# A change to a kernel

A Trainium2 kernel in raw Bass. Each change is traced through the code before it is run; then its result is given, and at the end why.

## The inputs

From the reference program:

~~~python
D_MODEL = 1024
BATCH = 1
SEQ = 128
DEPTH = 2
DEC_BATCH = 1
DEC_SEQ = 1024
PAST_LEN = 128
GRID_W = 64
CHUNK = 64
Q_BLOCK = 128
CONV_W = 3
EPS = 1e-6
GDN_HEADS = 4
GDN_DK = 128
GDN_DV = 128
GDN_WIDTH = GDN_HEADS * GDN_DV
N_HEADS = 8
KV_HEADS = 2
HEAD_DIM = 64
GROUP = N_HEADS // KV_HEADS
ATTN_WIDTH = N_HEADS * HEAD_DIM
KV_WIDTH = KV_HEADS * HEAD_DIM
ATTN_SCALE = HEAD_DIM ** -0.5
ROT_AXIS = HEAD_DIM // 2
ROPE_BASE = 10000.0
SSM_HEADS = 16
SSM_HEAD_DIM = 64
D_INNER = SSM_HEADS * SSM_HEAD_DIM
SSM_GROUPS = 2
SSM_STATE = 128
SSM_XBC = D_INNER + 2 * SSM_GROUPS * SSM_STATE
IN_SPLITS = (3 * GDN_WIDTH, GDN_WIDTH, 2 * GDN_HEADS, 2 * GDN_HEADS,
             ATTN_WIDTH, KV_WIDTH, KV_WIDTH, ATTN_WIDTH,
             SSM_XBC, D_INNER, 2 * SSM_HEADS,
             3 * D_MODEL)
IN_WIDTH = sum(IN_SPLITS)
kernel_name = 'hybrid_gdn_gqa_ssd_prefix_dit_step'
~~~

The reference program's inputs, by name, type and shape:

~~~text
x_prompt: float32 [1, 128, 1024]
x_sample: float32 [1, 1024, 1024]
cache_k: float32 [1, 2, 128, 2, 64]
cache_v: float32 [1, 2, 128, 2, 64]
state_gdn: float32 [1, 2, 2, 4, 128, 128]
state_ssm: float32 [1, 2, 2, 16, 64, 128]
c: float32 [1, 1024]
c_ctx: float32 [1024]
norm_w: float32 [2, 1024]
w_mod: float32 [2, 1024, 3072]
b_mod: float32 [2, 3072]
w_in: float32 [2, 1024, 9008]
gdn_conv_w: float32 [2, 3, 1536]
gdn_a_log: float32 [2, 2, 4]
gdn_dt_bias: float32 [2, 2, 4]
gdn_norm_w: float32 [2, 128]
attn_q_norm: float32 [2, 64]
attn_k_norm: float32 [2, 64]
ssm_conv_w: float32 [2, 3, 1536]
ssm_conv_b: float32 [2, 1536]
ssm_a_log: float32 [2, 2, 16]
ssm_dt_bias: float32 [2, 2, 16]
ssm_d: float32 [2, 16]
ssm_norm_w: float32 [2, 1024]
w_branch_a: float32 [2, 512, 1024]
w_branch_b: float32 [2, 512, 1024]
w_branch_c: float32 [2, 1024, 1024]
w_out: float32 [2, 1024, 1024]
final_norm_w: float32 [1024]
~~~

## The kernel

This version passes the check below. Parts that the changes do not touch are left out, as marked.

~~~python
from contextlib import ExitStack
import numpy as np
import concourse.bass as bass
from concourse import mybir
ALU = mybir.AluOpType
ACT = mybir.ActivationFunctionType
F32 = mybir.dt.float32
F32R = mybir.dt.float32r
AX_X = mybir.AxisListType.X
P = 128
DEPTH = 2
D_MODEL = 1024
# ... lines 13 to 88 left out
def backbone_kernel(nc, A, O, table, rope_table):
    with ExitStack() as ctx:
# ... lines 91 to 376 left out
        waits_held = sem("waits_held")
# ... lines 378 to 431 left out
        g_clear = sem("g_clear")
        beta_in = sem("beta_in")
# ... lines 434 to 477 left out
        ssm_prod = [sem(f"ssm_prod{i}") for i in range(2)]
# ... lines 479 to 481 left out
        g_mm = [sem(f"g_mm{i}") for i in range(2)]
        g_ev = [sem(f"g_ev{i}") for i in range(2)]
        g_r = [sem(f"g_r{i}") for i in range(2)]
        g_v = [sem(f"g_v{i}") for i in range(2)]
        g_qs = [sem(f"g_qs{i}") for i in range(2)]
        g_qv = [sem(f"g_qv{i}") for i in range(2)]
        g_xz = [sem(f"g_xz{i}") for i in range(2)]
        at_t = [sem(f"at_t{i}") for i in range(2)]
        at_c = [sem(f"at_c{i}") for i in range(2)]
        mod_in = [sem(f"mod_in{i}") for i in range(4)]
        scan_in = [[sem(f"scan_in{d}{i}") for i in range(2)] for d in range(2)]
        def barrier(e, l, k):
            e.sem_inc(waits_held, 1)
            e.drain().then_inc(phase_done, 1)
            e.wait_ge(phase_done, l * 5 * NPH + 5 * k)
            e.sem_inc(waits_held, 1)
        NEXT = DEPTH - 1
        def gate_done(l, r):
            return 5 + l * 14 + r + 1
        def next_done(l, g):
            return 5 + l * 14 + 5 + g + 1
        def rows_done(l, i):
            return 4 + l * 12 + i + 1
        def tiles(e, body):
            with e.Fori(0, NT // 2) as i:
                for p in range(2):
                    body(i * 2 + p, p, i)
            body(NT - 1, 0, NT // 2)
        def scan_tile(t, d):
            return NS if is_tile(t, NS) else t if d == 0 else (NS - 1) - t
        def states_before(l, t):
            return l * 17 + 8 + t + 1
        def turned_heads(p):
            return PSUM[:, 3072 * p:3072 * p + 768]
        def is_tile(t, u):
            return isinstance(t, int) and t == u
        def cols(t):
            return slice(t * P, t * P + P) if isinstance(t, int) else bass.ds(t * P, P)
        def one(c):
            return slice(c, c + 1) if isinstance(c, int) else bass.ds(c, 1)
        def nth(l, t, k, of):
            return (l * of + k) * NT + t
        def loaded(l, p, i, k):
            return ((l * 3 + k) * (5 - p) + i + 1) * 16
        def job_of(what, t):
            return JOBS.index((what, t))
        def squared_at(l, what, t):
            return (l * 4 + 2) * NT + SQUARES.index((what, t)) + 1
        def y_step(l, what, t):
            return l * 3 * NT + NT + Y_STEPS.index((what, t)) + 1
# ... lines 532 to 538 stand in the diff
                e.dma_start(u_raw[c * 32 + h:c * 32 + 32:GH, d].rearrange("t (j i) -> t j i", i=SOLVE),
                            gdn_tile_d[0:NS, at, 6 * d, h * P + c * SOLVE:h * P + c * SOLVE + SOLVE]).then_inc(beta_in, 16)
            e.dma_start(u_raw[32 * d + c:32 * d + 16:4, 2].rearrange("h (j i) -> h j i", i=SOLVE),
                        gdn_tile_d[NS, at, 6 * d].rearrange("j (h t) -> h j t", t=P)[:, :, at]).then_inc(beta_in, 16)
# ... lines 543 to 549 stand in the diff
            for d in range(2):
                e.dma_start(kq_t[d][t % 2][:], gdn_tile_d[tile_of(t, d), :, 3 * d + 1:3 * d + 3]).then_inc(kq_in[t % 2], 16)
# ... lines 552 to 558 stand in the diff
                    e.dma_start(gd[d]["XY"][t % 2][at, :, at], src.rearrange("h x (j i) -> j h x i", i=SOLVE)).then_inc(in_, 16)
        def slot(l, t, h):
            return l * (NS * AH + 1) + t * AH + h
        def stored_count(l, t):
            return (l * (5 - t % 2) + t // 2) * 16
        def tile_of(t, d):
            return t if d == 0 or t == NS else NS - 1 - t
        def made(l, t, what):
            inverse = ("T5", "X5", "Y5", "T6", "Y6")
            if what in inverse:
                if t == 0:
                    return l * 87 + 1 + inverse.index(what)
                t -= 1
            if t < NS - 1:
                return l * 87 + 5 + t * 10 + 1 + ("KS", "QS", "YR", "T5", "KV", "X5", "Y5", "T6", "QV", "Y6").index(what)
            if t == NS - 1:
                return l * 87 + 75 + 1 + ("KS", "QS", "YR", "T5", "X5", "Y5", "T6", "QV", "Y6").index(what)
            return l * 87 + 84 + 1 + ("YR", "KV", "QV").index(what)
        def turned(l, t, what):
            return l * 5 * NT + t * 5 + 1 + ("T5", "X5", "Y5", "T6", "Y6").index(what)
        def slot_of(d, p, k):
            return (av_t, kq_t)[k[0]][d][p][:, 1 - k[1] if d else k[1]]
        LOWER5 = ((slice(32, 64), slice(0, 32)), (slice(96, 128), slice(64, 96)))
        UPPER5 = tuple((c, r) for r, c in LOWER5)
        T5_AT = (LOWER5, UPPER5)
        Y5_AT = (UPPER5, LOWER5)
        X5_AT = (LOWER5[0], UPPER5[1])
        FIRST, SECOND = slice(0, 64), slice(64, 128)
        T6_AT = ((SECOND, FIRST), (FIRST, SECOND))
        Y6_AT = ((FIRST, SECOND), (SECOND, FIRST))
        def split_count(l, m):
            return l * (NG // 2) + m
        def load_group(sp, l, p, m, src):
            sp.wait_ge(w_ready[p], split_count(l, m) + 1)
            sp.dma_start(w_raw[p][:, 0:src.shape[1], 0:src.shape[2]], src).then_inc(w_loaded[p], 16)
        def split_in_place(dve, l, g):
            n, p = G_ATT + g, g % 2
            hi, (raw, lo) = (half_hi[p], half_lo[p]) if g < 8 else (full_hi[p], full_lo[p])
            dve.wait_ge(w_loaded[p], 16 * split_count(l, n // 2) + 16)
            dve.tensor_copy(hi[:], raw[:])
            dve.drain()
            dve.tensor_tensor(lo[:], raw[:], hi[:].bitcast(F32), ALU.subtract).then_inc(w_ready[p], 1)
        def split_group(dve, l, n, p, m, kt):
            dve.wait_ge(w_loaded[p], 16 * split_count(l, m) + 16)
            dve.wait_ge(acc_ready[1], l * NG + n + 1)
            dve.tensor_copy(w_hi[p][:, 0:kt], w_raw[p][:, 0:kt])
            dve.drain()
            dve.tensor_tensor(w_lo[p][:, 0:kt], w_raw[p][:, 0:kt], w_hi[p][:, 0:kt].bitcast(F32),
                              ALU.subtract).then_inc(w_ready[p], 1)
        def multiply_group(pe, l, n, p, m, kt, x_hi, x_lo):
# ... lines 609 to 623 left out
        def groups(e, base, count, body):
            with e.Fori(0, count // 2) as i:
# ... lines 626 to 628 left out
        def _(sp):
# ... lines 630 to 644 left out
            with sp.Fori(0, DEPTH) as l:
# ... lines 646 to 685 left out
                barrier(sp, l, 1)
# ... lines 687 to 690 left out
                sp.wait_ge(g_clear, l * 3 + 1)
                for c in range(4):
                    at = slice(c * SOLVE, (c + 1) * SOLVE)
                    sp.dma_start(beta_p[at, 0:2], betarow_d[:, 0:NS * GH, at].rearrange("d r j -> r d j")).then_inc(beta_in, 16)
                for d in range(2):
                    sp.dma_start(beta_p[32 * d:32 * d + 16, 2], betarow_d[d, NS * GH:].rearrange("h (c j) -> (h c) j", c=4)).then_inc(beta_in, 16)
# ... lines 697 to 702 left out
                barrier(sp, l, 2)
# ... lines 704 to 721 left out
                sp.dma_start(v_all[:, NT], A["cache_v"][0, l].rearrange("t g d -> t (g d)")).then_inc(x_in_sb, 16)
                sp.wait_ge(qk_done, l * NT + 9)
                sp.dma_start(O["cache_k"][0, l].rearrange("t g d -> t (g d)"), qk[0][:, AH:10].rearrange("p h d -> p (h d)")).then_inc(states_out, 16)
                sp.dma_start(O["cache_v"][0, l].rearrange("t g d -> t (g d)"), v_all[:, NS]).then_inc(states_out, 16)
                sp.wait_ge(states_out, l * 96 + 32)
                barrier(sp, l, 3)
                def zb_load(t):
                    sp.dma_start(z_b[:], proj_d[t, :, B_ZB:B_ZB + 4]).then_inc(zb_in, 16)
                def ob_store(t, p):
                    sp.wait_ge(gated, nth(l, t, 0, 3) + 1)
                    sp.dma_start(obz_d[:, :, cols(t)].rearrange("k p t -> p k t"), o_bz[p][:]).then_inc(ob_out[p], 16)
                zb_load(0)
                for t in range(NT):
                    ob_store(t, t % 2)
                    if t < NS:
                        zb_load(t + 1)
                barrier(sp, l, 4)
                def xin_load(t, p):
                    sp.dma_start(xin[p][:], proj_d[t, :, B_XBC:B_XBC + 12]).then_inc(tile_in[p], 16)
                def tokens_out(t):
                    sp.wait_ge(sp_xr, l * NT + t + 1)
                    for d in range(2):
                        if d:
                            sp.wait_ge(pool_made, l * 3 * NT + t + 1)
                        sp.dma_start(ssm_tok_d[d][t][:, 0:D_MODEL], x_rest[t % 2][d][:].rearrange("p h q -> p (h q)")).then_inc(tile_stored, 16)
                        sp.dma_start(ssm_tok_d[d][t][:, D_MODEL:1280], xt[t % 2][:, D_MODEL:1280]).then_inc(tile_stored, 16)
                xin_load(0, 0)
                xin_load(1, 1)
                sp.wait_ge(xy_done, l * 4 + 4)
                for d in range(2):
                    sp.dma_start(xy_d[d], xy_out[:, d]).then_inc(xy_stored, 16)
                    for h in range(GH):
                        sp.dma_start(xy_p_d[d, h::4], xy_out[32 * d + 4 * h:32 * d + 4 * h + 4, 2]).then_inc(xy_stored, 16)
                for d in range(2):
                    sp.dma_start(s_io[d][:], A["state_ssm"][0, l, d].rearrange("(b h) p n -> (h p) b n", h=2)).then_inc(state_in[d], 16)
                for t in range(NT):
                    tokens_out(t)
                    if t + 2 < NT:
                        xin_load(t + 2, t % 2)
                sp.wait_ge(tile_stored, (l + 1) * NT * 64)
                barrier(sp, l, 5)
                def ssm_loads(t, d):
                    tt = scan_tile(t, d)
                    if t != NS - 1:
                        sp.dma_start(xs[d][t % 2][:], ssm_tok_d[d][tt]).then_inc(scan_in[d][t % 2], 16)
                    if t != NS:
                        sp.dma_start(c_t[d][t % 2][:], proj_d[tt, :, B_XBC + 10:B_XBC + 12]).then_inc(scan_in[d][t % 2], 16)
                for t in range(NT):
                    for d in range(2):
                        if t >= 2:
# ... lines 772 to 787 stand in the diff
                    j, p, raw = g % 4, g % 2, (half_lo if g < 8 else full_lo)[g % 2][0]
                    src = A[name][l].rearrange("(k p) n -> p k n", p=P)[:, :, j * GW:(j + 1) * GW]
                    if g >= 2:
                        sp.wait_ge(acc_ready[1], acc_done(l, G_ATT + g - 2, 1))
                        sp.sem_inc(waits_held, 1)
                    sp.wait_ge(w_ready[p], split_count(l, (G_ATT + g) // 2) + 1)
                    sp.dma_start(raw[:], src).then_inc(w_loaded[p], 16)
                def wide_load(u):
                    blk, b, gate = u % 8, u % 2, branches[u // 8][2]
                    if u == 24:
                        sp.wait_ge(acc_ready[1], acc_done(l, G_SSM + 3, 1))
                        sp.sem_inc(waits_held, 1)
                    sp.wait_ge(wide_free[b], l * 16 + u // 2 + 1)
                    dst = wide_br[b] if u < 24 else wide[b]
                    if u < 24:
                        sp.dma_start(dst[:].rearrange("p (t n) -> p t n", n=P), proj_d[:, :, gate + blk].rearrange("t p n -> p t n")).then_inc(wide_in[b], 16)
                    else:
                        sp.dma_start(dst[:], x_d[blk]).then_inc(wide_in[b], 16)
                def zc_load(t):
                    sp.dma_start(z_c[t % 2][:], proj_d[t, :, B_ZC:B_ZC + KT]).then_inc(tile_in[t % 2], 16)
                def za_load(t):
                    sp.dma_start(z_a[t % 2][:], proj_d[t, :, B_ZA:B_ZA + 4]).then_inc(ain_in[t % 2], 16)
                def job_load(job):
                    what, t = job
                    if t + 2 < NT:
                        sp.wait_ge(gated, (l * 3 + 1) * NT + job_of(what, t) + 1)
                        (za_load if what == "o" else zc_load)(t + 2)
                for t in range(2, NT):
                    for d in range(2):
                        sp.wait_ge(g_mm[d], made(l, t - 2, "YR"))
                        sp.sem_inc(waits_held, 1)
                    inverse_loads(sp, t)
                    tile_loads(sp, t)
                    for d in range(2):
                        sp.wait_ge(g_mm[d], made(l, t - 2, "QV"))
                    kq_loads(sp, t)
                    if t == 2:
                        for p in range(2):
                            sp.wait_ge(ob_out[p], (l + 1) * (5 - p) * 16)
                            sp.sem_inc(waits_held, 1)
                        sp.dma_start(ob_raw[:], obz_d.rearrange("k p t -> p k t")).then_inc(zb_in, 16)
                for d in range(2):
                    sp.wait_ge(g_mm[d], made(l, NS - 1, "QV"))
                    sp.sem_inc(waits_held, 1)
                weights_load(0)
                weights_load(1)
                for t in range(2):
                    zc_load(t)
                    za_load(t)
                for d in range(2):
                    sp.wait_ge(state[d], (l + 1) * 17)
                    sp.dma_start(O["state_gdn"][0, l, d].rearrange("h k v -> k h v"), gd[d]["S"][:]).then_inc(states_out, 16)
                barrier(sp, l, 7)
# ... lines 841 to 859 left out
        def _(pe):
# ... lines 861 to 907 left out
            with pe.Fori(0, DEPTH) as l:
# ... lines 909 to 930 left out
                def gate_products(run):
# ... lines 932 to 936 left out
                    elif run == 4:
# ... lines 938 to 940 left out
                def decay_products(run):
# ... lines 942 to 946 left out
                    elif run == D_SUMS:
# ... lines 948 to 952 left out
                    elif run == D_ROWS:
# ... lines 954 to 962 left out
                    elif run == D_LAST:
# ... lines 964 to 978 left out
                barrier(pe, l, 1)
# ... lines 980 to 1001 left out
                barrier(pe, l, 2)
# ... lines 1003 to 1042 left out
                barrier(pe, l, 3)
# ... lines 1044 to 1084 left out
                for t in range(NS):
                    for h in range(AH):
# ... lines 1087 to 1090 left out
                        elif t + 1 < NS:
# ... lines 1092 to 1101 left out
                        elif h:
                            values(t, h - 1)
                        elif t:
# ... lines 1105 to 1121 left out
                barrier(pe, l, 4)
# ... lines 1123 to 1166 left out
                barrier(pe, l, 5)
                for d in range(2):
                    pe.wait_ge(state_in[d], l * 32 + 16)
                    for b in range(8):
                        last = pe.transpose(PSUM[:, d * 2048 + b * P:d * 2048 + (b + 1) * P], s_io[d][:, b], ident)
                    last.then_inc(ssm_prod[d], 1)
                def ssm_step(t, p, loads):
                    for d in range(2):
                        pe.wait_ge(scan_in[d][p], scan_loaded(l, p, loads))
                        pe.wait_ge(state[d], l * 17 + (t + 1))
                        for g in range(SG):
                            last = pe.matmul(bank(4 * d + g), c_t[d][p][:, g], s_ssm[d][:, g * 512:(g + 1) * 512], start=True, stop=True)
                        last.then_inc(ssm_prod[d], 1)
                        if is_tile(t, NS - 1):
                            continue
                        for g in range(SG):
                            last = pe.matmul(bank(4 * d + 2 + g), xs[d][p][:, 1024 + g * P:1024 + (g + 1) * P],
                                             xs[d][p][:, g * 512:(g + 1) * 512], start=True, stop=True)
                        last.then_inc(ssm_prod[d], 1)
                with pe.Fori(0, 3) as i:
                    for p in range(2):
                        ssm_step(i * 2 + p, p, i * 2 + 2)
                ssm_step(NS - 2, 0, 8)
                ssm_step(NS - 1, 1, 7)
                for d in range(2):
                    pe.wait_ge(scan_in[d][0], scan_loaded(l, 0, 9))
                    pe.sem_inc(waits_held, 1)
                    for b in range(8):
                        last = pe.matmul(bank(4 * d + 2, P, b * P), xs[d][0][:, b * P:(b + 1) * P],
                                         xs[d][0][:, 1024 + b // 4 * P:1024 + (b // 4 + 1) * P], start=True, stop=True)
                    last.then_inc(ssm_prod[d], 1)
                barrier(pe, l, 6)
                def products(d, n, lhs, rhs):
                    for h in range(GH):
                        last = pe.matmul(bank(n, P, h * P), lhs(h), rhs(h), start=True, stop=True)
                    last.then_inc(g_mm[d], 1)
                def operand(t, d, k):
                    return lambda h: slot_of(d, t % 2, k)[:, h * P:(h + 1) * P]
                def x_of(t, d):
                    return gd[d]["XY"][t % 2][:, 0::2]
                def y_of(t, d):
                    return gd[d]["XY"][t % 2][:, 1::2]
                def blocks(n, h, at, lhs, rhs):
                    for rs, cs in at:
                        width = cs.stop - cs.start
                        last = pe.matmul(bank(n, width, h * P + cs.start)[rs], lhs[:, rs], rhs[:, cs], start=True, stop=True)
                    return last
                def both(body):
                    for h in range(GH):
                        for d in range(2):
                            last = body(d, h)
                            if h == GH - 1:
# ... lines 1219 to 1229 stand in the diff
                            pe.wait_ge(g_qv[d], l * NT + t - 1)
                            pe.sem_inc(waits_held, 1)
                    both(lambda d, h: blocks(4 * d, h, T5_AT[d], operand(t, d, K_A)(h), x_of(t, d)[:, h]))
                def xy_five(t):
                    for d in range(2):
                        pe.wait_ge(g_ev[d], turned(l, t, "T5"))
                        pe.sem_inc(waits_held, 1)
                    both(lambda d, h: blocks(4 * d + 1, h, (X5_AT[d],), y_of(t, d)[:, h], gd[d]["T"][:, h]))
                    if t:
                        for d in range(2):
                            pe.wait_ge(g_qs[d], l * NT + t)
                            pe.sem_inc(waits_held, 1)
                    both(lambda d, h: blocks(4 * d + 2, h, Y5_AT[d], gd[d]["T"][:, h], y_of(t, d)[:, h]))
                def t_six(t):
                    for d in range(2):
                        if 0 < t < NS:
                            pe.wait_ge(state[d], states_before(l, t))
                        pe.wait_ge(g_ev[d], turned(l, t, "X5"))
                        pe.sem_inc(waits_held, 1)
                    both(lambda d, h: blocks(4 * d + 3, h, (T6_AT[d],), operand(t, d, K_A)(h), x_of(t, d)[:, h]))
                def y_six(t):
                    for d in range(2):
                        pe.wait_ge(g_ev[d], turned(l, t, "T6"))
                        pe.sem_inc(waits_held, 1)
                    both(lambda d, h: blocks(4 * d + 1, h, (Y6_AT[d],), gd[d]["T6"][:, h], y_of(t, d)[:, h]))
                t_five(0)
                xy_five(0)
                t_six(0)
                y_six(0)
                for t in range(NT):
                    n, p, more = l * NT + t, t % 2, t + 1 < NT
                    if more:
                        for d in range(2):
                            pe.wait_ge(state[d], states_before(l, t))
                            products(d, 4 * d + 3, lambda h: qk_t[d][p][:, 4 + h], lambda h: gd[d]["S"][:, h])
                        for d in range(2):
                            pe.wait_ge(g_ev[d], turned(l, t, "Y6"))
                            products(d, 4 * d + 2, lambda h: qk_t[d][p][:, h], lambda h: gd[d]["S"][:, h])
                    for d in range(2):
                        y = y_of(t, d)
                        if more:
                            pe.wait_ge(g_r[d], n + 1)
                            products(d, 4 * d + 1, lambda h: y[:, h], lambda h: gd[d]["R"][:, h])
                        else:
                            pe.wait_ge(g_ev[d], turned(l, t, "Y6"))
                            products(d, 4 * d + 1, lambda h: y[:, h], operand(t, d, K_V))
                    if more:
                        t_five(t + 1)
                    pe.wait_ge(kq_in[p], (l * (5 - p) + t // 2 + 1) * 32)
# ... lines 1279 to 1296 left out
                barrier(pe, l, 7)
# ... lines 1298 to 1406 left out
        def _(act):
# ... lines 1408 to 1422 left out
            with act.Fori(0, DEPTH) as l:
# ... lines 1424 to 1438 left out
                def decay_copies(run):
# ... lines 1440 to 1443 left out
                    elif run == D_ROWS:
# ... lines 1445 to 1452 left out
                    elif run == D_LAST:
# ... lines 1454 to 1456 left out
                for run, (kind, pairs, col, _) in enumerate(PROJ_RUNS):
                    def body(n, p, m, j, kind=kind, st=stored, cv=conv, tq=th):
                        for b in range(2):
# ... lines 1460 to 1467 left out
                            elif kind == "kv_small" and j == 1:
# ... lines 1469 to 1492 left out
                barrier(act, l, 1)
# ... lines 1494 to 1519 left out
                barrier(act, l, 2)
# ... lines 1521 to 1557 left out
                    if t >= 2:
                        stack_out(t - 2)
                    if t == NT:
                        high_parts(NT)
                stack_out(NT)
                barrier(act, l, 3)
                for t in range(NS):
                    for h in range(AH):
                        m, s = slot(l, t, h), h % 2
                        act.wait_ge(at_m, m + 1)
                        act.activation(prob[s][:], PSUM[:, 1536 * s:1536 * s + T], ACT.Exp, bias=row_max[:, t % 2, h:h + 1],
                                       accum_out=row_sum[:, t % 2, h:h + 1]).then_inc(at_e, 1)
                        act.wait_ge(at_t[1], m + 1)
                        act.activation(prob_t[s][:, 4:9], PSUM[:, 1536 * s + 512:1536 * s + T].rearrange("p (j t) -> p j t", t=P), ACT.Copy).then_inc(at_c[1], 1)
                m = slot(l, NS, 0)
                act.wait_ge(at_m, m + 1)
                act.activation(prob[0][:, 0:1024], prob[0][:, 0:1024], ACT.Exp).then_inc(at_e, 1)
                act.wait_ge(at_t[1], m + 1)
                act.activation(prob_t[0][:, 4:8], PSUM[:, 2048:2560].rearrange("p (j t) -> p j t", t=P), ACT.Copy).then_inc(at_c[1], 1)
                barrier(act, l, 4)
                for t in range(NT):
                    n, p = l * NT + t, t % 2
                    act.wait_ge(transposed, nth(l, t, 2, 5) + 1)
                    if t >= 2:
                        act.wait_ge(tile_stored, (n - 1) * 64)
                    act.activation(xt[p][:], PSUM[:, 0:1280], ACT.Copy).then_inc(out_ready, 1)
                    for d in range(2):
                        for half in range(2):
                            act.wait_ge(sp_d, n * 4 + 2 * d + half + 1)
                            if t:
                                act.wait_ge(sp_w, n * 4 - 3 + 2 * half + d)
                            hs = slice(8 * half, 8 * half + 8)
                            src = PSUM[:, 1536 + 1024 * half:2560 + 1024 * half].rearrange("p (h l) -> p h l", l=P)
                            act.activation(e_ssm[d][:, hs], src, ACT.Exp).then_inc(sp_e, 1)
                    if t >= 2:
                        act.wait_ge(sp_yd, (n - 1) * 2)
                    for h in range(SH):
                        last = act.activation(d_x[p][:, h], xt[p][:, h * SP_:(h + 1) * SP_], ACT.Copy, scale=rows[:, 80 + h:81 + h])
                    last.then_inc(sp_dx, 1)
                barrier(act, l, 5)
                for d in range(2):
                    act.wait_ge(ssm_prod[d], l * 17 + 1)
                    act.activation(s_ssm[d][:], PSUM[:, d * 2048:d * 2048 + 1024], ACT.Copy).then_inc(state[d], 1)
                for d in range(2):
                    act.dma_start(gd[d]["S"][:], A["state_gdn"][0, l, d].rearrange("h k v -> k h v")).then_inc(state_in[d], 16)
                tile_loads(act, 0)
                kq_loads(act, 0)
                act.wait_ge(g_clear, l * 3 + 3)
                act.sem_inc(waits_held, 1)
# ... lines 1607 to 1612 stand in the diff
                barrier(act, l, 6)
                def take(t, d, what, n, at, buf, first, step, scale):
                    act.wait_ge(g_mm[d], made(l, t, what))
                    for rs, cs in at:
                        src = bank(n).rearrange("p (h t) -> p h t", t=P)[rs, :, cs]
                        last = act.activation(buf[rs, first::step, cs], src, ACT.Copy, scale=scale)
                    last.then_inc(g_ev[d], 1)
                def take_t5(t, d):
                    take(t, d, "T5", 4 * d, T5_AT[d], gd[d]["T"], 0, 1, -1.0)
                def take_x5(t, d):
                    take(t, d, "X5", 4 * d + 1, (X5_AT[d],), gd[d]["XY"][t % 2], 0, 2, 1.0)
                def take_y5(t, d):
                    take(t, d, "Y5", 4 * d + 2, Y5_AT[d], gd[d]["XY"][t % 2], 1, 2, 1.0)
                def take_t6(t, d):
                    take(t, d, "T6", 4 * d + 3, (T6_AT[d],), gd[d]["T6"], 0, 1, -1.0)
                def take_y6(t, d):
                    take(t, d, "Y6", 4 * d + 1, (Y6_AT[d],), gd[d]["XY"][t % 2], 1, 2, 1.0)
                def take_all(t, ds):
                    for f in (take_x5, take_y5, take_t6, take_y6):
                        for d in ds:
                            f(t, d)
                for d in range(2):
                    take_t5(0, d)
                take_all(0, range(2))
                for t in range(NT):
                    for d in range(2):
                        act.wait_ge(g_mm[d], made(l, t, "YR"))
                        act.activation(gd[d]["V"][:].rearrange("p h t -> p (h t)"), bank(4 * d + 1), ACT.Copy).then_inc(g_v[d], 1)
                    if t + 1 < NT:
                        for d in range(2):
                            take_t5(t + 1, d)
                        take_all(t + 1, range(2))
                barrier(act, l, 7)
                def square_o(t):
                    if t:
                        act.wait_ge(sums_made, nth(l, t - 1, 2, 4) + 1)
                    act.activation(o_sq[:], o_acc[:, t].rearrange("p (h d) -> p h d", d=GD), ACT.Square).then_inc(squared, 1)
                def square_y(t):
                    act.wait_ge(gated, (l * 3 + 1) * NT + job_of("y", t) + 1)
                    act.wait_ge(y_summed, l * NT + t)
                    act.activation(y_sq[:], y_t[:, t], ACT.Square).then_inc(squared, 1)
                def o_high(t):
                    act.wait_ge(gated, (l * 3 + 1) * NT + job_of("o", t) + 1)
                    act.activation(b_hi[:, 0:4, cols(t)], o_t[:, t], ACT.Copy).then_inc(hi_made, 1)
                def y_high_b(t):
                    act.wait_ge(pool_made, y_step(l, "w", t))
                    act.activation(y_hi_b[:, :, cols(t)], y_t[:, t, 4:KT], ACT.Copy).then_inc(hi_made, 1)
                def y_high_a(t):
                    act.activation(b_hi[:, 4:KT, cols(t)], y_t[:, t, 0:4], ACT.Copy).then_inc(hi_made, 1)
                square_o(0)
                for s, (what, t) in BESIDE[0].items():
# ... lines 1664 to 1669 left out
                    elif t + 1 < NT:
# ... lines 1671 to 1699 left out
        def _(pool):
# ... lines 1701 to 1732 left out
            with pool.Fori(0, DEPTH) as l:
# ... lines 1734 to 1750 left out
                for kind, pairs, col, blk in PROJ_RUNS:
# ... lines 1752 to 1764 left out
                    elif stored + 2 * pairs == 35:
# ... lines 1766 to 1780 left out
                barrier(pool, l, 1)
                pool.memset(beta_p[:], 0.0)
                pool.memset(u_raw[:, 2], 0.0)
                pool.drain().then_inc(g_clear, 1)
                pool.sem_inc(g_clear, 1)
# ... lines 1786 to 1800 left out
                barrier(pool, l, 2)
# ... lines 1802 to 1820 left out
                barrier(pool, l, 3)
# ... lines 1822 to 1836 left out
                barrier(pool, l, 4)
# ... lines 1838 to 1851 left out
                barrier(pool, l, 5)
# ... lines 1853 to 1858 left out
                pool.drain().then_inc(g_clear, 1)
# ... lines 1860 to 1865 left out
                barrier(pool, l, 6)
# ... lines 1867 to 1880 left out
                barrier(pool, l, 7)
# ... lines 1882 to 1891 left out
                for what, t in BESIDE[0].values():
                    if what == "y":
                        weigh_y(t)
                    elif t + 1 < NT:
# ... lines 1896 to 1903 left out
        def _(dve):
# ... lines 1905 to 1924 left out
            with dve.Fori(0, DEPTH) as l:
# ... lines 1926 to 1934 left out
                def modulation(first, count, src):
                    dve.tensor_tensor(mod[:, first:first + count], src,
                                      over(vec[:, V_BMOD + first:V_BMOD + first + count], 2), ALU.add)
# ... lines 1938 to 1968 left out
                def decay_values(run):
# ... lines 1970 to 1979 left out
                    elif run == D_TERMS:
# ... lines 1981 to 2008 left out
                    elif run == D_SUMS:
# ... lines 2010 to 2024 left out
                    elif run == D_LAST:
# ... lines 2026 to 2030 left out
                for run, (kind, pairs, col, _) in enumerate(PROJ_RUNS):
                    def body(n, p, m, j, kind=kind, st=stored, cv=conv, tq=th):
                        for b in range(2):
# ... lines 2034 to 2046 left out
                            elif kind == "silu":
# ... lines 2048 to 2057 left out
                    elif run == len(PROJ_RUNS) - 1:
# ... lines 2059 to 2073 left out
                barrier(dve, l, 1)
# ... lines 2075 to 2097 left out
                barrier(dve, l, 2)
# ... lines 2099 to 2107 left out
                    dve.wait_ge(a_v, l * NT + t + 1)
                    dve.tensor_tensor(qk[p][:], turned_heads(p)[:, 0:640].rearrange("p (h d) -> p h d", d=AD), over(q_r[p][:], AD), ALU.mult)
                    dve.drain()
                    dve.tensor_tensor(qk[p][:], qk[p][:], qk_gain[:], ALU.mult).then_inc(scaled, 1)
                    dve.drain()
                    dve.tensor_tensor(qk_c[p][:], qk[p][:], again(rope[:, t, 0], 10), ALU.mult)
                def rotate(t):
                    p = t % 2
                    dve.wait_ge(a_sin, l * NT + t + 1)
                    dve.tensor_tensor(qk[p][:], qk_c[p][:], qk_s[p][:], ALU.add).then_inc(qk_done, 1)
                def low_parts(t):
                    p = t % 2
                    dve.wait_ge(a_hi, l * (NT + 1) + t + 1)
                    if t < NT:
                        dve.tensor_tensor(q_hl[p][:, :, AD:P], qk[p][:, 0:AH], q_hl[p][:, :, 0:AD].bitcast(F32), ALU.subtract)
                        src = qk[p][:, AH:10]
                    else:
                        src = ain[1][:, 0].rearrange("p (g d) -> p g d", d=AD)
                    four = "p g (c d) -> p g c d"
                    dve.tensor_tensor(k_ll[p][:].rearrange(four, c=2), src.unsqueeze(2).broadcast_to([P, KVH, 2, AD]),
                                      k_hh[p][:].bitcast(F32).rearrange(four, c=2), ALU.subtract).then_inc(a_split, 1)
                head_sums(0)
                for t in range(NT + 1):
                    dve.drain()
                    if t:
                        rotate(t - 1)
                    if t + 1 < NT:
                        head_sums(t + 1)
                    if t < NT:
                        scale_heads(t)
                    if t:
                        low_parts(t - 1)
                low_parts(NT)
                dve.wait_ge(mod_used, next_done(l, 8))
                dve.tensor_copy(mod[:, 0:16], bank(5, 32, GW).rearrange("p (k c) -> p k c", c=2))
                barrier(dve, l, 3)
                def head_max(t, h):
                    dve.wait_ge(at_s, slot(l, t, h) + 1)
                    dve.tensor_reduce(row_max[:, t % 2, h:h + 1], PSUM[:, 1536 * (h % 2):1536 * (h % 2) + T], AX_X, ALU.max, negate=True).then_inc(at_m, 1)
                def prompt_max():
                    m = slot(l, NS, 0)
                    dve.wait_ge(at_s, m + 1)
                    dve.tensor_reduce(row_max[:, 0], heads(PSUM[:, 0:1024]), AX_X, ALU.max, negate=True)
                    dve.drain()
                    dve.wait_ge(at_t[1], m - 1)
                    dve.tensor_tensor(heads(prob[0][:, 0:1024]), heads(PSUM[:, 0:1024]), over(row_max[:, 0], P), ALU.add).then_inc(at_m, 1)
                def square(x):
                    return x.rearrange("p (j i) -> p j i", i=SOLVE)
                u4 = u_sol[:].rearrange("p s (j i) -> p s j i", i=SOLVE)
# ... lines 2157 to 2163 stand in the diff
                    dve.drain()
                    dve.tensor_tensor(bk2_p[:], bk2_p[:], beta_p[:], ALU.mult)
                    dve.drain()
                def solve_product(m):
                    shape = [P, 3, m, SOLVE - m]
                    part = u_tmp[:, :, 0:m * (SOLVE - m)].rearrange("p s (j i) -> p s j i", i=SOLVE - m)
                    dve.drain()
                    dve.tensor_tensor(part, u4[:, :, 0:m, m:m + 1].broadcast_to(shape), w4[:, :, m:m + 1, m:SOLVE].broadcast_to(shape), ALU.mult)
                def solve_update(m):
                    part = u_tmp[:, :, 0:m * (SOLVE - m)].rearrange("p s (j i) -> p s j i", i=SOLVE - m)
                    dve.drain()
                    dve.tensor_tensor(w4[:, :, 0:m, m:SOLVE], w4[:, :, 0:m, m:SOLVE], part, ALU.subtract)
                def solve_slot(i):
                    if i < 4:
                        if i == 0:
                            solve_begin()
                        s, rs, d = blocks[i]
                        dst = u_sol[rs, s].rearrange("p (i j) -> p j i" if d else "p (j i) -> p j i", i=SOLVE)
                        dve.tensor_tensor(dst, square(u_raw[rs, s]), over(bk2_p[rs, s], SOLVE), ALU.mult)
                    elif i < 8 or 54 <= i < 58:
                        m = 35 - i if i < 8 else 58 - i
                        solve_product(m)
                        solve_update(m)
                    elif i < 54:
                        m = 27 - (i - 8) // 2
                        if i % 2:
                            solve_update(m)
                        else:
                            solve_product(m)
                    elif i < 62:
                        if i == 58:
                            dve.drain()
                        s, rs, d = blocks[i - 58]
                        scale = over(bk2_p[rs, s], SOLVE) if d else again(bk2_p[rs, s], SOLVE)
                        dve.tensor_tensor(square(xy_out[rs, s, 1 - d]), square(w_inv[rs, s]), scale, ALU.mult).then_inc(u_done, 1)
                def out_scale(t):
                    dve.reciprocal(inv_sum[:], row_sum[:, t % 2])
                    dve.drain()
                    dve.tensor_scalar(inv_sum[:], inv_sum[:], 0.5, None, ALU.mult)
                    dve.drain()
                    dve.wait_ge(at_v, l * NT + t + 1)
                    dve.tensor_tensor(o_att[:], bank(7).rearrange("p (h d) -> p h d", d=AD), over(inv_sum[:], AD), ALU.mult).then_inc(o_norm, 1)
                def out_gate(t):
                    dve.wait_ge(zb_in, l * 160 + t * 16 + 16)
                    dve.wait_ge(o_tr, l * NT + t + 1)
                    if t >= 2:
                        dve.wait_ge(ob_out[t % 2], (l * (5 - t % 2) + t // 2) * 16)
                    dve.tensor_tensor(o_bz[t % 2][:], heads(bank(7)), z_b[:], ALU.mult).then_inc(gated, 1)
                head_max(0, 0)
                for t in range(NS):
                    for h in range(AH):
# ... lines 2215 to 2218 left out
                        elif t + 1 < NS:
# ... lines 2220 to 2236 left out
                barrier(dve, l, 4)
# ... lines 2238 to 2268 left out
                barrier(dve, l, 5)
                for t in range(NS):
                    for d in range(2):
                        tt = scan_tile(t, d)
                        dve.wait_ge(ssm_prod[d], l * 17 + 2 + 2 * t)
                        dve.tensor_tensor(y_tmp[d][:].rearrange("p (h q) -> p h q", q=SP_), PSUM[:, 2048 * d:2048 * d + 1024].rearrange("p (h q) -> p h q", q=SP_),
                                          over(e_cum[:, d, tt, 4:20], SP_), ALU.mult)
                        if t < NS - 1:
                            dve.wait_ge(ssm_prod[d], l * 17 + 3 + 2 * t)
# ... lines 2278 to 2281 left out
                barrier(dve, l, 6)
# ... lines 2283 to 2369 left out
                for t in range(NT):
# ... lines 2371 to 2399 left out
                    elif t == NS:
# ... lines 2401 to 2415 left out
                barrier(dve, l, 7)
# ... lines 2417 to 2513 left out
~~~

## The check

Each version is built for the chip and then run in the instruction-level simulator with its race detector on. The run must end, and the outputs must be finite and agree with the reference within bounds. A version can fail by a data race, a semaphore race, a deadlock, NaN or inf, wrong values, a read of memory that it has not written, or a refusal by the build. The simulator fills memory that was never written with NaN and refuses most reads of bytes that still belong to an earlier tile.

## Change 1, to the kernel above

~~~diff
--- before.py
+++ after.py
@@ -532,7 +532,7 @@
         def rows_of(kt, p):
             return (half_hi[p], half_lo[p][1]) if kt == 4 else (full_hi[p], full_lo[p][1])
         def scan_loaded(l, p, count):
-            return (l * (33 - 2 * p) + count) * 16
+            return (l * (33 - 8 * p) + count) * 16
         def blocks_in(e, c, d):
             at = slice(c * SOLVE, (c + 1) * SOLVE)
             for h in range(GH):
@@ -543,7 +543,7 @@
         def tile_loads(e, t):
             for d in range(2):
                 tt = tile_of(t, d)
-                in_ = scan_in[d][t % 2] if t else beta_in
+                in_ = scan_in[d][t % 2] if t > 1 else beta_in
                 e.dma_start(av_t[d][t % 2][:], gdn_tile_d[tt, :, 3 * d:3 * d + 4:3]).then_inc(in_, 16)
                 e.dma_start(qk_t[d][t % 2][:], proj_d[tt, :, B_GDN:B_GDN + 8]).then_inc(in_, 16)
         def kq_loads(e, t):
@@ -552,7 +552,7 @@
         def inverse_loads(e, t):
             for d in range(2):
                 tt = tile_of(t, d)
-                in_ = scan_in[d][t % 2] if t else beta_in
+                in_ = scan_in[d][t % 2] if t > 1 else beta_in
                 for c in range(4):
                     at = slice(c * SOLVE, (c + 1) * SOLVE)
                     src = xy_d[d, c * 32 + tt * 4:c * 32 + tt * 4 + 4] if tt < NS else xy_p_d[d, 4 * c:4 * c + 4]
@@ -772,16 +772,10 @@
                             sp.wait_ge(state[d], l * 17 + t)
                             sp.sem_inc(waits_held, 1)
                         ssm_loads(t, d)
-                for d in range(2):
-                    sp.wait_ge(ssm_prod[d], l * 17 + 16)
-                    sp.sem_inc(waits_held, 1)
-                tile_loads(sp, 1)
-                inverse_loads(sp, 1)
-                kq_loads(sp, 1)
+                barrier(sp, l, 6)
                 for d in range(2):
                     sp.wait_ge(ssm_s_out, l * 2 + d + 1)
                     sp.dma_start(O["state_ssm"][0, l, d].rearrange("(b h) p n -> (h p) b n", h=2), s_io[d][:]).then_inc(states_out, 16)
-                barrier(sp, l, 6)
                 branches = (("w_branch_b", 4, B_GATE + 8), ("w_branch_a", 4, B_GATE), ("w_branch_c", KT, B_GATE + 16), ("w_out", KT, None))
                 def weights_load(g):
                     name, kt, _ = branches[g // 4]
@@ -1219,11 +1213,11 @@
                                 last.then_inc(g_mm[d], 1)
                 def t_five(t):
                     for d in range(2):
-                        if t:
-                            pe.wait_ge(scan_in[d][t % 2], scan_loaded(l, t % 2, 9 - 2 * (t % 2) + 6 * (t // 2 + t % 2)))
+                        if t > 1:
+                            pe.wait_ge(scan_in[d][t % 2], scan_loaded(l, t % 2, 9 - 2 * (t % 2) + 6 * (t // 2)))
                             pe.sem_inc(waits_held, 1)
-                        else:
-                            pe.wait_ge(beta_in, l * 928 + 928)
+                        elif t == 0:
+                            pe.wait_ge(beta_in, l * 1120 + 1120)
                             pe.sem_inc(waits_held, 1)
                         if t >= 2:
                             pe.wait_ge(g_xz[d], l * 7 + t - 1)
@@ -1607,6 +1601,9 @@
                 act.wait_ge(xy_stored, l * 160 + 160)
                 act.sem_inc(waits_held, 1)
                 inverse_loads(act, 0)
+                tile_loads(act, 1)
+                kq_loads(act, 1)
+                inverse_loads(act, 1)
                 for d in range(2):
                     act.wait_ge(ssm_prod[d], l * 17 + 17)
                     act.activation(s_io[d][:], PSUM[:, d * 2048 + 1024:d * 2048 + 2048].rearrange("p (b n) -> p b n", n=P), ACT.Copy).then_inc(ssm_s_out, 1)
@@ -2157,7 +2154,7 @@
                 w4 = w_inv[:].rearrange("p s (j i) -> p s j i", i=SOLVE)
                 blocks = ((0, slice(0, P), 0), (1, slice(0, P), 1), (2, slice(0, 32), 0), (2, slice(32, 64), 1))
                 def solve_begin():
-                    dve.wait_ge(beta_in, l * 928 + 736)
+                    dve.wait_ge(beta_in, l * 1120 + 736)
                     dve.tensor_scalar(bk2_p[:], u_raw[:, :, 0:SOLVE * SOLVE:SOLVE + 1], EPS, None, ALU.add)
                     dve.drain()
                     dve.reciprocal(bk2_p[:], bk2_p[:])
~~~

### Trace

1. The diff, hunk by hunk.
 - `scan_loaded`: the per-layer base for parity 1 goes from 31 to 25 (`33 - 8 * p`); parity 0 stays 33.
 - `tile_loads`, `inverse_loads`: tile 1 now increments `beta_in` instead of `scan_in[d][1]`.
 - SP: the two waits on `ssm_prod[d]` for `l * 17 + 16` and the three tile-1 loads go; `barrier(sp, l, 6)` moves ahead of the `state_ssm` stores.
 - PE `t_five`: t = 0 waits for `beta_in` 1120 per layer, t = 1 has no load wait, and odd t ≥ 3 uses a new `scan_in` count.
 - ACT: tile-1 loads are issued after `inverse_loads(act, 0)`. They write `av_t[d][1]`, `qk_t[d][1]`, `kq_t[d][1]`, `XY[1]`.
 - DVE `solve_begin`: the base goes from 928 to 1120 per layer.

2. Does `beta_in` add up? `blocks_in` has four DMAs over h plus one, so 5 per (c, d) and 40 over four c and two d. SP adds 4 + 2 for `beta_p`: 46 DMAs, 736. A tile adds 2 × 2 loads and 2 × 4 inverse loads, 12 DMAs or 192. With tiles 0 and 1 the total is 736 + 384 = 1120. Layer 0 waits at 736 and 1120, layer 1 at 1856 and 2240. The sums agree.

3. Can the wait at 736 be met by tile loads? `solve_begin` runs between DVE barriers 3 and 4, and ACT issues tile loads only after `barrier(act, l, 5)`. For layer 1, PE has held the full 1120 of layer 0 before later barriers. Different increments cannot fill this count.

4. Does `scan_in` add up? For parity 0, t = 0, 2, 4, 6 give `xs` and `c_t` (8) and t = 8 gives `xs` only: 9. GDN tiles 2, 4, 6, 8 add 24, so 33. For parity 1, t = 1, 3, 5 give 6 and t = 7 gives `c_t` only: 7. Tiles 3, 5, 7 add 18, so 25, matching `33 - 8`. The `t_five` wait at t = 2 is 9 + 6 = 15; at t = 3 it is 7 + 6 = 13; at t = 7, 7 + 18 = 25; at t = 8, 9 + 24 = 33. Each is the full count issued so far. In layer 1, `ssm_step(NS - 1, 1, 7)` waits for (25 + 7) × 16, equally the full count. The next parity-1 increment is tile 3, behind `made(l, 1, "YR")` and barrier 6.

5. What did the removed SP waits order? Count 16 of `ssm_prod[d]` is one for the transposes, 14 for t = 0..6, one for t = 7. It says PE has taken the parity-1 wait at count 7. The old tile-1 loads incremented that same `scan_in[d][1]`, and an early increment could have met that wait wrongly. They now increment `beta_in`, which no scan step waits on, so this purpose is gone.

6. Did those waits also guard bytes? They came after PE's last reads of `c_t[d][1]` and `s_ssm[d]`. If `av_t[d][1]`, `qk_t[d][1]`, `kq_t[d][1]` or `XY[1]` overlaid these or `xs`, the new ACT DMAs would write while the scan reads. The allocation lines are left out. The printed names are distinct, and the parity-0 members of the same buffers are already loaded by ACT during the scan. No printed line shows an overlay; this stays a residual risk.

7. Is `XY[1]` cleared before its load? ACT waits `g_clear` at `l * 3 + 3` before `inverse_loads(act, 0)`, and the third increment comes from `pool.drain().then_inc(g_clear, 1)` after barrier 5. The memsets themselves are left out. ACT issues tile 1 after that wait, so a clear in front of that drain is ordered. The source `xy_d` is covered by ACT's `xy_stored` wait for 160: two stores plus eight, ten per layer, times 16. `gdn_tile_d` and `proj_d` are read as for tile 0.

8. Does every reader of tile 1 have a wait? `t_five(1)` has none of its own, but PE held `beta_in` 1120 for both d in `t_five(0)`. The Trainium skill states that only the full DMA count means all data landed; 1120 is the full count of all 70 DMAs, so an intermediate mix cannot pass. That covers `av_t`, `qk_t` and `XY[1]`. `kq_t[d][1]` has its own count: PE waits `(l * 4 + 0 + 1) * 32` at t = 1, and two DMAs give 32. ACT's `take_x5(1, d)` writes `XY[1]` only after `g_mm` from PE, itself after 1120. The DVE lines of the GDN loop are left out.

9. Does PE lose a PSUM order by dropping the t = 1 wait? `t_five(1)` writes `bank(4 * d)`. `take_t5(0, d)` read that bank, and `xy_five(0)` already waited `g_ev[d]` for "T5". The dropped wait only followed scan products from before barrier 6, and PE passes that barrier itself.

10. Does the moved SP barrier deadlock? SP enters barrier 6 after issuing its last `ssm_loads`; those waits need `state[d]` up to `l * 17 + 8`, from the scan. ACT's new DMAs wait for nothing from SP beyond `xy_stored`, whose stores SP issued before barrier 5. ACT then reaches `ssm_prod` 17 and its barrier. `waits_held` receives fewer increments, and no printed line waits on it.

11. Is `s_io` safe with stores after the barrier? SP still waits `ssm_s_out` at `l * 2 + d + 1` before each store. Formerly no printed wait for their completion stood before barrier 6 either. The next printed write under the name `s_io` is the next layer's load, after SP's `states_out` wait of `l * 96 + 32`, which at l = 1 is 128: six DMAs of layer 0 and two of layer 1. For that write the order holds.

12. Are ACT's WAR hazards across layers closed? The layer-0 readers of `av_t[d][1]`, `kq_t[d][1]` and `XY[1]` end before barrier 7; layer 1 loads come after its barrier 5. A DMA from ACT is a form already used for tile 0, with the same access patterns and shapes.

13. Weighing: all changed counts close exactly, and no cycle appears. The riskiest new access is the early ACT write of parity-1 buffers during the SSM scan. On the read side it is closed by `pe.wait_ge(beta_in, l * 1120 + 1120)`; on the clear side by the `g_clear` wait. An unseen overlay with `c_t` or `s_ssm` would make it a data race, but the semaphore role of the removed waits explains them without one. The version is expected to pass.

Verdict before the run: it passes the check (chance of passing: 77 in 100).

### Result

The version passed the check. It also gave the right result on a Trainium2 chip.

## Why change 1 passed

A near version failed with a semaphore race:

~~~text
SemaphoreRace: SP (I-1130) increments semaphore 253:scan_in01 from 64 to 80 and is not ordered after PE (I-10174)'s wait for it >= 64, which can be met by SP (I-1110) (incremented it to 48), SP (I-1111) (incremented it to 64) and also by SP (I-1111) (incremented it to 64) and this update: on hardware the wait may pass after either.
~~~

From that version to this one (the hunks that bear on the fault; 2 others are left out):

~~~diff
--- before.py
+++ after.py
@@ -544,5 +544,5 @@
             for d in range(2):
                 tt = tile_of(t, d)
-                in_ = scan_in[d][t % 2] if t else beta_in
+                in_ = scan_in[d][t % 2] if t > 1 else beta_in
                 e.dma_start(av_t[d][t % 2][:], gdn_tile_d[tt, :, 3 * d:3 * d + 4:3]).then_inc(in_, 16)
                 e.dma_start(qk_t[d][t % 2][:], proj_d[tt, :, B_GDN:B_GDN + 8]).then_inc(in_, 16)
@@ -553,5 +553,5 @@
             for d in range(2):
                 tt = tile_of(t, d)
-                in_ = scan_in[d][t % 2] if t else beta_in
+                in_ = scan_in[d][t % 2] if t > 1 else beta_in
                 for c in range(4):
                     at = slice(c * SOLVE, (c + 1) * SOLVE)
@@ -773,10 +773,4 @@
                             sp.sem_inc(waits_held, 1)
                         ssm_loads(t, d)
-                    if t == 4:
-                        sp.wait_ge(g_clear, l * 3 + 3)
-                        sp.sem_inc(waits_held, 1)
-                        inverse_loads(sp, 1)
-                    elif t in (5, 6):
-                        (tile_loads if t == 5 else kq_loads)(sp, 1)
                 barrier(sp, l, 6)
                 for d in range(2):
@@ -1220,9 +1214,9 @@
                 def t_five(t):
                     for d in range(2):
-                        if t:
-                            pe.wait_ge(scan_in[d][t % 2], scan_loaded(l, t % 2, 9 - 2 * (t % 2) + 6 * (t // 2 + t % 2)))
+                        if t > 1:
+                            pe.wait_ge(scan_in[d][t % 2], scan_loaded(l, t % 2, 9 - 2 * (t % 2) + 6 * (t // 2)))
                             pe.sem_inc(waits_held, 1)
-                        else:
-                            pe.wait_ge(beta_in, l * 928 + 928)
+                        elif t == 0:
+                            pe.wait_ge(beta_in, l * 1120 + 1120)
                             pe.sem_inc(waits_held, 1)
                         if t >= 2:
@@ -1608,4 +1602,7 @@
                 act.sem_inc(waits_held, 1)
                 inverse_loads(act, 0)
+                tile_loads(act, 1)
+                kq_loads(act, 1)
+                inverse_loads(act, 1)
                 for d in range(2):
                     act.wait_ge(ssm_prod[d], l * 17 + 17)
~~~

The place most easily broken is the semaphore that counts tile 1's early loads. It holds because `in_ = scan_in[d][t % 2] if t > 1 else beta_in` keeps them off the scan's semaphore. `ssm_step` waits on no `beta_in`; PE takes it later, at the full `l * 1120 + 1120`.

In the near version SP ran `inverse_loads(sp, 1)` at t = 4 on `scan_in[d][1]`. By then t = 1 and t = 3 had each issued `xs` and `c_t`, four DMAs, 64. PE's step 3 waits for exactly that, `scan_loaded(0, 1, 4)`. SP's t = 4 wait on `state[d]` reaches 4: the initial copy and steps 0 to 2. It does not show that PE has passed step 3's wait, or that the DMAs of t = 3 have completed. Hence the message: I-1130, likely tile 1's first inverse load for d = 0, goes from 64 to 80 unordered after that wait and after the increments that it counted.

The kernel before the change used the same semaphore, protected by `sp.wait_ge(ssm_prod[d], l * 17 + 16)`, after PE's last parity-1 scan wait. The change removes that wait and the need for it.

The deciding rule comes from the message: an increment that an earlier wait did not count but that could help meet it must be ordered after that wait or after the increments that the wait counted. The Trainium skill agrees: DMAs in flight on one semaphore can fill each other's count.

The trace in hindsight. The forecast was right. Step 5 decided it: it named the removed `ssm_prod` wait as the guard of the parity-1 `scan_in` wait and showed that `beta_in` takes over; steps 2, 4 and 8 closed the counts. The recount gives 46 × 16 = 736, 70 × 16 = 1120, and 33 and 25 per layer. Steps 2 and 3 rest on left-out calls of `blocks_in` and `solve_slot`, step 6 on left-out allocations, step 7 on left-out memsets. The detector reported no overlay for step 6's doubt, and the chip run separately gave the right result.

To carry over. When loads move earlier onto a shared DMA semaphore, find the last wait on it that the issuing engine is proven to be past, or whose counted increments it is proven to follow; a removed wait is no longer needed for the count if the loads count on a semaphore whose next wait needs its full total; whether it also guarded bytes must be checked apart.
